# A change to a kernel

A Trainium2 kernel in Tile. Each change is traced through the code before it is run; then its result is given, and at the end why.

## The inputs

From the reference program:

~~~python
D_MODEL = 1024
BATCH = 1
SEQ = 512
DEPTH = 2
DN_HEADS = 8
DN_HEAD_DIM = 128
DN_WIDTH = DN_HEADS * DN_HEAD_DIM
DN_CONV = 4
DN_CHUNK = 64
SWA_Q_HEADS = 16
SWA_KV_HEADS = 2
SWA_HEAD_DIM = 64
SWA_GROUP = SWA_Q_HEADS // SWA_KV_HEADS
SWA_WIDTH = SWA_Q_HEADS * SWA_HEAD_DIM
SWA_KV_WIDTH = SWA_KV_HEADS * SWA_HEAD_DIM
WINDOW = 128
SWA_BLOCK = 128
ROPE_THETA = 500000.0
ROPE_DIM = SWA_HEAD_DIM // 4
D_FF = 2816
FFN_CONV = 3
EPS = 1e-6
IN_SIZES = (3 * DN_WIDTH, DN_WIDTH, DN_HEADS, DN_HEADS, SWA_WIDTH, SWA_KV_WIDTH, SWA_KV_WIDTH, D_MODEL, D_MODEL)
IN_TOTAL = 4 * DN_WIDTH + 2 * DN_HEADS + SWA_WIDTH + 2 * SWA_KV_WIDTH + 2 * D_MODEL
DEPTH_2 = 1
CHUNK = 64
LEFT_CHUNKS = 8
BAND_CHUNKS = LEFT_CHUNKS + 1
BAND = BAND_CHUNKS * CHUNK
N_HEADS = 8
HEAD_DIM = 64
ATTN_WIDTH = N_HEADS * HEAD_DIM
MAX_REL = 128
N_REL = CHUNK + MAX_REL
ATTN_SCALE = 1.0 / math.sqrt(HEAD_DIM)
NEG_INF = -1e30
SSM_WIDTH = 512
SSM_GROUP = 16
SSM_GROUPS = SSM_WIDTH // SSM_GROUP
def setup_inputs(seed=0):
    out = dict(first_inputs(seed))
    for name, value in second_inputs(seed + 1).items():
        if name != "x":
            out[name + "_2"] = value
    return out
def setup_inputs(seed=0):
    import zlib
    import numpy as np
    out = dict(_drawn_inputs(seed))
    spreads = {}
    factors = {'norm_mix': 4.42,
     'dn_norm': 6.836,
     'swa_q_norm': 8.0,
     'swa_k_norm': 8.0,
     'swa_sinks': 4.686,
     'norm_ffn': 2.903,
     'ffn_conv_b': 4.975,
     'norm_gain_2': 8.0,
     'rel_bias_2': 8.0,
     'ssm_a_re_2': 64.0,
     'ssm_a_im_2': 64.0,
     'ssm_log_dt_2': 64.0,
     'ssm_b_re_2': 64.0,
     'ssm_b_im_2': 64.0,
     'ssm_c_re_2': 64.0,
     'ssm_c_im_2': 64.0,
     'b_glu_2': 60.488,
     'gate_bias_2': 45.395,
     'final_gain_2': 7.925}
    for name, (base, spread) in spreads.items():
        noise = np.random.default_rng([zlib.crc32(name.encode()), seed]).standard_normal(out[name].shape)
        drawn = base * np.exp(spread * noise) if base else spread * noise
        out[name] = __import__('jax').numpy.asarray(drawn.astype(out[name].dtype))
    for name, factor in factors.items():
        out[name] = (out[name] * factor).astype(out[name].dtype)
    return out
~~~

## The kernel

This version passes the check below. Parts that the changes do not touch are left out, as marked.

~~~python
from contextlib import ExitStack, contextmanager
import numpy as np
import concourse.bass as bass
import concourse.tile as tile
from concourse import mybir
F32 = mybir.dt.float32
F32R = mybir.dt.float32r
I32 = mybir.dt.int32
AF = mybir.ActivationFunctionType
ALU = mybir.AluOpType
AX = mybir.AxisListType
ADD, SUB, MUL, MAX, MIN = ALU.add, ALU.subtract, ALU.mult, ALU.max, ALU.min
D = 1024
T = 512
DEPTH = 2
NH = 8
# ... lines 17 to 28 stand in the diff
PI2_B = 0.0019350051879882812
PI2_C = 3.019916050561733e-07
RND = 12582912.0
# ... lines 32 to 35 left out
W_GB, W_BG, W_D, W_AR, W_AI, W_DT, W_NG, W_N = 0, 16, 24, 28, 44, 60, 76, 84
V_CONV, V_DNN, V_FC, V_FCB = 0, 96, 97, 97 + 66
V_ADA = V_FCB + 22
# ... lines 39 to 49 stand in the diff
        self.p_raw = pool("raw", 3)
        self.p_hi = pool("whi", 3)
        self.p_lo = pool("wlo", 3)
        self.p_h = pool("h", 2)
        self.p_b4 = pool("b4", 8)
        self.p_qk = pool("qk", 4)
        self.p_t2 = pool("t2", 5)
        self.p_t1 = pool("t1", 3)
        self.p_ts = pool("ts", 2)
        self.p_row = pool("row", 1)
        self.dram = pool("dram", 1, space=bass.MemoryType.DRAM)
        self.mod = [self.dram.tile([1, D], F32, name="mod%d" % i, tag="mod%d" % i, bufs=1) for i in range(2 * DEPTH)]
# ... lines 62 to 69 stand in the diff
    @contextmanager
    def on(self, lane):
        old, self.lane = self.lane, lane
        yield
        self.lane = old
    def b4(self, name, shape=(128, 1024), dt=F32, lane=None):
        lane = lane or self.lane
        return self.p_b4.tile(list(shape), dt, name=name, tag=lane + "4", bufs={"f": 8, "x": 6}[lane])
    def t2(self, name, shape=(128, 512), dt=F32):
        return self.p_t2.tile(list(shape), dt, name=name, tag=self.lane + "2", bufs={"f": 5, "x": 2}[self.lane])
    def t1(self, name, shape=(128, 256), dt=F32):
        return self.p_t1.tile(list(shape), dt, name=name, tag="t1")
    def ts(self, name, n, dt=F32, bufs=None):
        size, bufs = next(c for c in {"f": ((8, 18), (16, 14), (32, 9), (96, 2)), "x": ((8, 18),)}[self.lane] if n <= c[0])
        t = self.p_ts.tile([128, size], dt, name=name, tag=self.lane + "c%d" % size, bufs=bufs)
        return t if n == size else t[:, 0:n]
    def S(self, name, shape=(128, 512), dt=F32):
        return self.pss.tile(list(shape), dt, name=name, tag=self.lane + "s")
    def Gp(self, name, shape=(128, 512)):
        return self.psg.tile(list(shape), F32, name=name, tag="g")
    def tt(self, out, a, b, op, eng=None):
        return (eng or self.V).tensor_tensor(out=out, in0=a, in1=b, op=op)
    def stt(self, out, a, s, b, op0, op1):
        return self.V.scalar_tensor_tensor(out=out, in0=a, scalar=s, in1=b, op0=op0, op1=op1)
    def tsc(self, out, a, s1, op0, s2=None, op1=None):
        if op1 is None:
            return self.V.tensor_scalar(out=out, in0=a, scalar1=s1, scalar2=None, op0=op0)
        return self.V.tensor_scalar(out=out, in0=a, scalar1=s1, scalar2=s2, op0=op0, op1=op1)
    def act(self, out, a, f, **kw):
        return self.A.activation(out, a, f, **kw)
    def mm(self, out, l, r, start=True, stop=True):
        return self.PE.matmul(out, l, r, start=start, stop=stop)
    def tr(self, out, a):
        return self.PE.transpose(out, a, self.ident if a.dtype == F32 else self.ident_r)
    def dump(self, name, ap):
        if name in self.dbg:
            d = self.dbg[name]
            self.SP.dma_start(out=d, in_=ap)
    def setup(self):
# ... lines 109 to 111 left out
        self.SP.dma_start(out=c[:, 0:128], in_=io["cst"][:, 0:128])
# ... lines 113 to 119 left out
        self.V.tensor_copy(self.ones_r, one.broadcast_to([128, 128]))
# ... lines 121 to 124 left out
        self.A.dma_start(out=cc, in_=io["ccol"])
# ... lines 126 to 130 left out
        self.vec = self.const.tile([128, DEPTH, V_N], F32, name="vec")
        self.A.dma_start(out=self.vec, in_=io["vec"])
    def setup_rest(self):
        io = self.io
        self.SP.dma_start(out=self.cst[:, 128:], in_=io["cst"][:, 128:])
        self.ident_r = self.const.tile([128, 128], F32R, name="ident_r")
        self.V.tensor_copy(self.ident_r, self.ident)
        self.tri_r = self.const.tile([128, 128], F32R, name="tri_r")
        self.V.tensor_copy(self.tri_r, self.tri)
        self.mprev_i = self.const.tile([128, 128], I32, name="mprev_i")
        self.SP.dma_start(out=self.mprev_i, in_=io["csti"])
        self.neg = self.const.tile([128, 1], F32, name="neg")
        self.V.memset(self.neg, -1e30)
        self.rows = self.const.tile([128, DEPTH, R_N], F32, name="rows")
        self.SP.dma_start(out=self.rows, in_=io["rowp"].partition_broadcast(128))
        pos = self.const.tile([128, 4], I32, name="pos")
        self.SP.dma_start(out=pos, in_=io["pos"])
        posf = self.const.tile([128, 4], F32, name="posf")
        self.V.tensor_copy(posf, pos)
# ... lines 150 to 169 left out
    def rsqrt(self, out, x, n, scale, eps, name, on_pool=False):
# ... lines 171 to 178 left out
        for _ in range(3):
# ... lines 180 to 183 left out
    def split(self, raw, n, eng=None):
        hi = self.p_hi.tile([128, 1024], F32R, name="whi", tag="whi")
        lo = self.p_lo.tile([128, 1024], F32R, name="wlo", tag="wlo")
        self.act(hi[:, :n], raw[:, :n], AF.Copy)
        self.tt(lo[:, :n], raw[:, :n], hi[:, :n].bitcast(F32), SUB, eng)
        return hi, lo
    def chunk(self, parts, kk, n, eng=None):
# ... lines 191 to 193 left out
        for w in parts:
            c = w.shape[1]
            self.SP.dma_start(out=v[:, :, o:o + c], in_=w.rearrange("(k p) c -> p k c", p=128))
            o += c
        hi, lo = self.split(raw, kk * n, eng)
        self.step()
        return self.views(hi, lo, kk, n)
    @staticmethod
    def views(hi, lo, kk, n):
        f = lambda t: t[:, :kk * n].rearrange("p (k c) -> p k c", k=kk)
        return f(hi), f(lo)
    def gemm_f(self, w, c0, act, consume, ntile=2, parts=None, split=False):
        kt = len(act)
        for g in range(ntile // 2):
            ps = [self.Gp("gf") for _ in range(2)]
            c = c0 + g * 256
            cols = [(c, 256)] if parts is None else [(p, 128) for p in parts]
            m = 2 if (w.tensor.name, c, 0) in self.pre else 4
            groups = [(k0, min(m, kt - k0)) for k0 in range(0, kt, m)]
            def load(k0, n):
                if (w.tensor.name, c, k0) in self.pre:
                    return self.pre.pop((w.tensor.name, c, k0))
                return self.chunk([w[k0 * 128:(k0 + n) * 128, p:p + m] for p, m in cols], n, 256)
            def mms(k0, n, hi, lo, ts):
                for ct in range(2):
                    o = slice(ct * 128, ct * 128 + 128)
                    for k in range(n):
                        ah, al = act[k0 + k]
# ... lines 222 to 228 stand in the diff
                    for a in ch:
                        mms(*a, ts)
            else:
# ... lines 232 to 235 left out
    def gemm_t(self, parts, act, consume, step=2, last=2):
        kt = len(act)
        n = sum(p.shape[1] for p in parts)
        ps = [self.Gp("gt") for _ in range(4)]
        groups = [(k0, min(step, kt - k0)) for k0 in range(0, kt, step)]
        def mms(t, k0, m, hi, lo):
            o = slice(t * 128, t * 128 + 128)
            for k in range(m):
                ah, al = act[k0 + k]
# ... lines 245 to 251 stand in the diff
            if i >= len(groups) - last:
                held.append((k0, m, hi, lo))
                continue
            for t in range(4):
                mms(t, k0, m, hi, lo)
# ... lines 257 to 260 left out
    def later(self, gen, rate=1):
        self.bg.append([gen, rate])
    def step(self):
# ... lines 264 to 267 left out
        if q:
            for _ in range(q[0][1]):
                try:
                    self.whole = next(q[0][0]) == "whole"
                except StopIteration:
                    q.pop(0)
                    break
    def drain(self):
# ... lines 276 to 301 stand in the diff
        for k in range(8):
            raw = self.p_raw.tile([128, 1024], F32, name="raw", tag="raw")
            self.SP.dma_start(out=raw, in_=self.io["w_ada"][l, k * 128:k * 128 + 128, o])
            if k:
                self.stt(acc, raw, self.cc[:, k:k + 1], acc, MUL, ADD)
            else:
                self.tsc(acc, raw, self.cc[:, 0:1], MUL)
            yield
        return acc
    def ada_col(self, l, part, acc, q):
        ps = self.S("ada", (128, 4, 128))
        for f in range(4):
            self.tr(ps[:, f], acc[:, (4 * q + f) * 128:(4 * q + f + 1) * 128])
        d = self.modc[:, l, part // 3, part % 3, 4 * q:4 * q + 4]
        self.V.tensor_reduce(out=d, in_=ps, op=ADD, axis=AX.X)
        c = V_ADA + 8 * part + 4 * q
        self.tt(d, d, self.vec[:, l, c:c + 4], ADD)
        if part % 3 == 1:
            c = V_NORM + 8 * (part // 3) + 4 * q
            self.stt(d, d, 1.0, self.vec[:, l, c:c + 4], ADD, MUL)
    def mod_cols(self, l, parts):
        for p in parts:
            acc = yield from self.ada_acc(l, p)
            for q in range(2):
                self.ada_col(l, p, acc, q)
            yield
    def mod_gate(self, l, part):
        acc = yield from self.ada_acc(l, part)
        hi, lo = self.split(acc, D)
        r, b = acc[0:1], acc[64:65]
        self.G.dma_start(out=b, in_=self.io["b_ada"][l:l + 1, part * D:part * D + D])
        for h in range(2):
            ps = self.S("ada")
            o = slice(h * 512, h * 512 + 512)
            self.mm(ps[0:1], self.ones_r[:, 0:1], hi[:, o], start=True, stop=False)
# ... lines 337 to 340 left out
        self.G.dma_start(out=self.mod[2 * l + part // 3], in_=r)
# ... lines 342 to 344 left out
        self.G.dma_start(out=a, in_=src.partition_broadcast(128))
# ... lines 346 to 354 left out
        self.G.tensor_scalar(out=s, in0=ss[:, 0:1], scalar1=ss[:, 1:2], scalar2=EPS, op0=ADD, op1=ADD)
        self.tt(s, s, self.mhalf[:, 0:1], ALU.pow, self.G)
        return s
    def norm_half(self, xn, t, q, a, b, h):
        ps = self.S("ntr", (128, 4, 128))
# ... lines 360 to 362 left out
        for f in range(4):
            c = slice(4 * q + f, 4 * q + f + 1)
            if f % 2:
                self.act(v[:, f], ps[:, f], AF.Identity, scale=a[:, c], bias=0.0 if b is None else b[:, c])
            elif b is None:
# ... lines 368 to 371 left out
        hi, lo = h[0][:, q * 4:q * 4 + 4, o], h[1][:, q * 4:q * 4 + 4, o]
        self.act(hi, v, AF.Copy)
        self.tt(lo, v, hi.bitcast(F32), SUB)
# ... lines 375 to 380 left out
    def first_norm(self, x0):
# ... lines 382 to 385 left out
        for t in range(4):
            m = self.b4("xm", lane="f")
            self.act(m, xs[t], AF.Square, accum_out=ss[:, t:t + 1])
# ... lines 389 to 391 left out
        def apply(q, acc):
            f2 = slice(2 * q, 2 * q + 2)
            with self.on("x"):
                ps = self.S("ada", (128, 2, 2))
            for part in range(2):
# ... lines 397 to 404 stand in the diff
                ps = self.S("ntr", (128, 2, 2, 128))
                v = self.t2("xn", (128, 2, 2, 128))
                for f in range(2):
                    for i in range(2):
                        self.tr(ps[:, f, i], xs[t + i][:, (2 * q + f) * 128:(2 * q + f) * 128 + 128])
                for f in range(2):
                    a, b = (self.modc[:, 0, 0, i, 2 * q + f:2 * q + f + 1] for i in (1, 0))
                    if f or q < 3:
                        self.act(v[:, f], ps[:, f], AF.Identity, scale=a, bias=b)
# ... lines 414 to 416 left out
                hi, lo = (x[:, f2, o].rearrange("p f (t c) -> p f t c", t=2) for x in h)
                self.act(hi, v, AF.Copy)
                self.tt(lo, v, hi.bitcast(F32), SUB)
        last = None
        for q in range(4):
            acc = self.t2("acc", (128, 2, 256))
            for k2 in range(4):
                raw = self.b4("wa", (128, 2, 2, 256), lane="x")
                for j in range(2):
                    k = 2 * k2 + j
                    self.SP.dma_start(out=raw[:, j], in_=self.io["w_ada"][0, k * 128:k * 128 + 128, 0:2 * D]
                                      .rearrange("p (a c) -> p a c", a=2)[:, :, q * 256:q * 256 + 256])
                    if k:
                        self.stt(acc, raw[:, j], self.cc[:, k:k + 1], acc, MUL, ADD)
                    else:
                        self.tsc(acc, raw[:, j], self.cc[:, 0:1], MUL)
                    if q and k == 2:
                        apply(q - 1, last)
            for c in (1024, 0):
                self.pre[w.tensor.name, c, 2 * q] = self.chunk([w[q * 256:q * 256 + 256, c:c + 256]], 2, 256, self.G)
            last = acc
        apply(3, last)
# ... lines 439 to 442 left out
    def conv(self, l, ps, ti, out):
        w = lambda j: self.vec[:, l, V_CONV + ti * 4 + j:V_CONV + ti * 4 + j + 1]
        acc = self.t2("cacc")
        self.act(acc, ps, AF.Copy, scale=w(3))
        for j in (2, 1, 0):
            s = 3 - j
            self.stt(acc[:, s:], ps[:, 0:T - s], w(j), acc[:, s:], MUL, ADD)
        th = self.t2("cth")
        self.act(th, acc, AF.Tanh, scale=0.5)
        self.stt(out, th, 1.0, acc, ADD, MUL)
    def dn_scalars(self, l, hact):
# ... lines 454 to 464 left out
        self.SP.dma_start(out=self.kvd, in_=kv.rearrange("p a h t d -> p a (h t d)"))
# ... lines 466 to 470 left out
        self.V.reciprocal(z, z)
# ... lines 472 to 483 left out
        ps = self.S("gsc", (128, 3, 32))
# ... lines 485 to 494 left out
        self.dn = dict(g=[v(a.bitcast(F32)) for a in g2], beta=v(bt), egc=v(e[:, 0:32]), edec=v(e[:, 32:64]), egl=v(e[:, 64:96]), neg=v(ne))
        self.dump("dn_g", x)
        self.dump("dn_e", e)
    def decays(self, b):
        dn, hs = self.dn, slice(2 * b, 2 * b + 2)
        rg = [self.b4("rg", (128, 8, 128), F32R) for _ in range(2)]
# ... lines 501 to 511 left out
    def delta_front(self, l, b, hact):
# ... lines 513 to 516 left out
        qk = [self.p_qk.tile([128, 2, T], F32, name="qk", tag="qk") for _ in range(2)]
# ... lines 518 to 521 left out
        def take(which):
            def f(h, ps):
                self.conv(l, ps, (8, 0)[which] + 2 * b + h, qk[h][:, which])
                tp = self.S("qktr", (128, 4, 128))
                for c in range(4):
                    self.tr(tp[:, c], qk[h][:, which, c * 128:c * 128 + 128])
                for c in range(4):
                    self.act(junk, tp[:, c], AF.Square, accum_out=s4[:, which, h, c:c + 1])
                if which == 0:
                    kr = self.t2("kraw", (128, 4, 128))
                    self.act(kr, tp, AF.Copy)
                    kps.append(kr)
# ... lines 534 to 572 left out
    def delta_z(self, l, b, hact):
        w = self.io["w_in"][l]
        sz = []
        def take_z(h, ps):
# ... lines 577 to 580 left out
            sz.append(z)
        self.gemm_f(w, 3072 + 256 * b, hact, take_z)
        return sz
# ... lines 584 to 591 stand in the diff
        for c in range(4):
            o = slice(c * 128, c * 128 + 128)
            kq = None
# ... lines 595 to 619 left out
            if c < 3:
                ns = self.p_t1.tile([128, 2, 128], F32, name="st", tag="st", bufs=2)
                for h in range(2):
                    if c:
                        self.stt(ns[:, h], st[:, h], dn["egl"][:, 2 * b + h, c:c + 1], os[:, 1, h], MUL, ADD)
                    else:
                        self.V.tensor_copy(ns[:, h], os[:, 1, h])
# ... lines 627 to 636 left out
        for h in range(2):
            for c in range(4):
                u = 4 * h + c
                self.act(junk, ot[:, h, c], AF.Square, accum_out=os_[:, u:u + 1])
# ... lines 641 to 643 left out
        self.rsqrt(orr, s2, 8, 1.0 / 128, EPS, "on")
        self.tt(orr, orr, sig, MUL)
        v3 = lambda a: a.rearrange("p (h t) -> p h t", h=2)
# ... lines 647 to 654 stand in the diff
                self.tr(tp[:, c], ot[:, h, c])
            of = self.t2("of")
            self.stt(of, tp.rearrange("p a b -> p (a b)"), self.vec[:, l, V_DNN:V_DNN + 1], sz[h], MUL, MUL)
            self.G.dma_start(out=odn[:, 2 * b + h], in_=of)
            yield
    def substitute(self, ua):
        s1 = lambda n, shape: self.p_t1.tile(list(shape), F32, name=n, tag="s1", bufs=5)
        nd = self.dram.tile([8, 8, 16, 16], F32, name="nd", tag="nd", bufs=2)
        for b in range(8):
            o = slice(b * 16, b * 16 + 16)
            self.SP.dma_start(out=nd[:, b].rearrange("u j i -> j u i"), in_=ua[o, :, 0, o])
        pn = s1("pn", (64, 16, 16))
        self.SP.dma_start(out=pn, in_=nd.rearrange("u b j i -> (u b) j i"))
# ... lines 668 to 671 left out
        for i in range(1, 16):
            tmp = s1("xt", (64, 16, 16))[:, :i, :i]
            self.tt(tmp, x.rearrange("p j c -> p c j")[:, :i, :i], pn[:, :i, i].unsqueeze(1).broadcast_to([64, i, i]), MUL)
            self.V.tensor_reduce(out=x[:, i, 0:i], in_=tmp, op=ADD, axis=AX.X)
        xd = self.dram.tile([8, 8, 16, 16], F32, name="xd", tag="xd", bufs=2)
        self.SP.dma_start(out=xd.rearrange("u b i c -> (u b) i c"), in_=x)
        xq = s1("xq", (128, 8, 16))
        self.SP.dma_start(out=xq, in_=xd.rearrange("u b i c -> (b i) u c"))
        return xq
    def inverse(self, ua, xq):
# ... lines 682 to 697 left out
        for o in halves:
            self.V.transpose(out=v2(wf[:, o]), in_=v2(xf[:, o]))
        ps = self.S("yps", (128, 8, 32))
# ... lines 701 to 708 left out
        ps = self.S("zps", (128, 8, 32))
# ... lines 710 to 718 left out
        for o in halves:
            self.V.transpose(out=v2(wf[:, o]), in_=v2(xf[:, o]))
# ... lines 721 to 760 left out
    def norm_rope(self, x, a, n, t0, wrow, scale, eng=None):
# ... lines 762 to 765 left out
        self.V.tensor_reduce(out=ss.rearrange("p (a n) -> p a n", a=a), in_=sq, op=ADD, axis=AX.X)
# ... lines 767 to 776 left out
        for i, (u, v) in enumerate(((x1, cs), (x2, sn), (x2, cs), (x1, sn))):
            self.tt(tmp[:, i], u, v, MUL, eng)
        self.tt(x1, tmp[:, 0], tmp[:, 1], SUB, eng)
        self.tt(x2, tmp[:, 2], tmp[:, 3], ADD, eng)
# ... lines 781 to 783 left out
        self.G.dma_start(out=k.rearrange("p t h d -> p (t h d)"), in_=self.kvd[:, 0, n])
        v = self.p_t1.tile([128, 4, 64], F32, name="swv", tag="st", bufs=2)
        self.G.dma_start(out=v.rearrange("p t d -> p (t d)"), in_=self.kvd[:, 1, n])
# ... lines 787 to 804 left out
    def swa_front(self, l, g, hact):
        q = [self.b4("swq", (128, 2, 8, 64)) for _ in range(2)]
# ... lines 807 to 813 left out
    def swa_chain(self, l, g, q2, osd):
# ... lines 815 to 832 left out
        for t in range(4):
            p = self.b4("pp", (128, 8, 128))
            mx, nm, den = self.ts("smx", 8), self.ts("snm", 8), self.ts("sden", 8)
            k0 = max(t - 1, 0)
            for i in range(4):
# ... lines 838 to 844 left out
                self.V.copy_predicated(cur, self.mprev_i.unsqueeze(1).broadcast_to([128, 2, 128]), prev)
                h = slice(2 * i, 2 * i + 2)
                self.V.tensor_reduce(out=mx[:, h], in_=cur, op=MAX, axis=AX.X)
                self.stt(nm[:, h], mx[:, h], -1.0, nsink[:, h], MUL, MIN)
                for j in range(2):
                    n = 2 * i + j
                    self.act(p[:, n], cur[:, j], AF.Exp, bias=nm[:, n:n + 1], accum_out=den[:, n:n + 1])
# ... lines 852 to 854 left out
            es = self.ts("ses", 8)
            self.tt(es, sink, nm, ADD)
            self.act(es, es, AF.Exp)
            self.tt(den, den, es, ADD)
            self.V.reciprocal(den, den)
# ... lines 860 to 867 stand in the diff
                tp = self.S("ptr", (128, 4, 128))
                for j in range(4):
                    self.tr(tp[:, j], p[:, 4 * i + j])
# ... lines 871 to 875 left out
            ops = self.S("pvo", (128, 4, 128))
            for i, pt in enumerate((pc, pv) if t else (pc,)):
                for e in range(2):
                    self.mm(ops[64 * e:64 * e + 64], sv[:, t - i], pt[:, e::2, :], start=i == 0, stop=i == min(t, 1))
            ot = self.t2("osw", (128, 4, 128))
            self.act(ot, ops, AF.Copy)
            self.G.dma_start(out=osd[:, 4 * g:4 * g + 4, t * 128:t * 128 + 128], in_=ot)
            yield
    def mixing(self, l, xin, xout, hact):
# ... lines 885 to 891 left out
        def run_out(i):
            while i not in ch:
                yield
            yield from self.delta_out(l, i, ch[i], zs[i], odn)
        for op in SEQ.split():
# ... lines 897 to 899 left out
            elif k == "C":
                self.chain(run_chain(i))
            elif k == "Z":
                zs[i] = self.delta_z(l, i, hact)
            elif k == "O":
                self.chain(run_out(i), True)
            elif k == "Q":
# ... lines 907 to 914 left out
        def reload(src, lanes):
            act = []
            for i in range(4):
                hi, lo = (self.b4(n, (128, 2, T), F32R, lanes[i]) for n in ("rhi", "rlo"))
                r = self.p_raw.tile([128, 1024], F32, name="raw", tag="raw")
                r = r.rearrange("p (j t) -> p j t", j=2)
                self.SP.dma_start(out=r, in_=src[:, 2 * i:2 * i + 2])
                self.act(hi, r, AF.Copy)
                self.tt(lo, r, hi.bitcast(F32), SUB)
                act += [(hi[:, j], lo[:, j]) for j in range(2)]
            return act
        mb = [self.p_qk.tile([128, 2, T], F32, name="mb", tag="qk") for _ in range(4)]
# ... lines 927 to 930 left out
        mv = [self.p_qk.tile([128, 4, T], F32, name="mv", tag="ua", bufs=2) for _ in range(2)]
# ... lines 932 to 952 left out
    def load_x(self, xin, lane, eng=None):
# ... lines 954 to 959 left out
    def add(self, w, act, xs, g=None, done=None):
        ss = [self.ts("nss", 2) for _ in range(4)]
        for c in range(2):
            o = slice(c * 512, c * 512 + 512)
            def f(t, ps):
                m = self.p_t2.tile([128, 512], F32, name="xm", tag="sz", bufs=3)
                x = xs[t][:, o]
                if g is not None:
                    self.tt(m, ps, g[:, o], MUL)
                    self.tt(x, x, m, ADD)
                else:
                    self.stt(x, ps, 0.25, x, MUL, ADD)
                if done:
                    self.act(m, x, AF.Square, scale=D ** -0.5, accum_out=ss[t][:, c:c + 1])
                    if c and t:
                        done(t - 1, ss[t - 1])
            self.gemm_t([w[:, o]], act, f, last=2 + c)
        if done:
            done(3, ss[3])
    def residual(self, w, act, xs, xout, g, a, b):
        h = self.new_h()
        def done(t, ss):
# ... lines 982 to 985 left out
    def ffn(self, l, hact, xin, xout):
# ... lines 987 to 998 left out
        def up(k, n):
            s, gs = [], []
            def fa(j, ps):
                i = k + j
                wc = lambda m: self.vec[:, l, V_FC + 3 * i + m:V_FC + 3 * i + m + 1]
                acc = self.t2("facc")
# ... lines 1005 to 1049 left out
        self.SP.dma_start(out=w, in_=self.io["vec2"])
# ... lines 1051 to 1195 left out
    def ssm(self, us, yd):
# ... lines 1197 to 1201 left out
        def table(q, i, n=2):
            t = self.p_qk.tile([128, 2, 4, 128], F32, name="stb", tag="qk")
            self.SP.dma_start(out=t[:, 0:n].rearrange("p i a b -> p i (a b)"), in_=self.park[q][:, i:i + n])
            return t
        def states(q):
            u = self.p_t2.tile([128, 4, 128], F32, name="su", tag="sz", bufs=3)
            self.SP.dma_start(out=u, in_=ud[q * 128:q * 128 + 128].rearrange("(a p) (r m) -> (p r) a m", p=32, r=4))
# ... lines 1209 to 1211 left out
            for i in range(2):
# ... lines 1213 to 1215 left out
                bu.append(ps)
            d0 = self.t2("sd0", (128, 4, 128))
            self.V.tensor_copy(d0, self.mag4[:, 4 * q:4 * q + 4].unsqueeze(2).broadcast_to([128, 4, 128]))
            self.G.memset(d0[:, :, 0:1], 0.0)
            a2, b2, h2 = (self.b4(n, (128, 2, 4, 128)) for n in ("sa", "sb", "sh"))
            for i in range(2):
# ... lines 1222 to 1225 left out
                self.V.tensor_tensor_scan(out=f(b), data0=f(d0), data1=f(a), initial=0.0, op0=MUL, op1=ADD)
# ... lines 1227 to 1241 left out
            self.act(y, yp, AF.Copy)
            self.G.dma_start(out=yd[q * 128:q * 128 + 128].rearrange("(a p) (s m) -> (p s) a m", p=32, s=4), in_=y)
        st = {}
# ... lines 1245 to 1256 stand in the diff
        kT = [self.b4("bk", (128, 2, T), F32R) for _ in range(2)]
        def take(i, ps):
            for e in range(2):
# ... lines 1260 to 1272 left out
    def band_chain(self, j, qT, kT, v, sz, out):
        io = self.io
        rel = self.b4("rel", (128, 2, 512))
        self.SP.dma_start(out=rel, in_=io["relb"][:, 2 * j:2 * j + 2])
        self.G.memset(rel[0:64, :, 448:512], -1e30)
        with self.on("f"):
            ops = self.S("bo", (128, 4, 128))
        for t in range(4):
# ... lines 1281 to 1283 left out
            for e in range(2):
# ... lines 1285 to 1291 left out
                self.V.tensor_reduce(out=mx, in_=p[:, :n], op=MAX, axis=AX.X)
                self.tsc(mx, mx, -1.0, MUL)
                self.act(p[:, :n], p[:, :n], AF.Exp, bias=mx, accum_out=den)
                self.V.reciprocal(den, den)
                self.tsc(p[:, :n], p[:, :n], den, MUL)
# ... lines 1297 to 1304 stand in the diff
                    self.tr(tp[:, k], p[:, k * 128:k * 128 + 128])
                pt = self.p_t2.tile([128, 4, 128], F32, name="bpt", tag="sz", bufs=3)
                self.act(pt[:, :nk], tp[:, :nk], AF.Copy)
                pts.append(pt)
                yield
            for k in range(nk):
                for e in range(2):
                    h = 2 * j + e
                    self.mm(ops[64 * e:64 * e + 64, t], v[k // 2][:, k % 2, h * 64:h * 64 + 64], pts[e][:, k], start=k == 0, stop=k == t)
            yield
        g = self.t2("bg")
        self.tt(g, ops.rearrange("p a b -> p (a b)"), sz, MUL)
        self.pair(g, out, j % 2)
    def second(self, hact, xin, out):
        io = self.io
        w = io["w_in_2"][0]
        us = [self.b4("us", (128, 2, T)) for _ in range(2)]
# ... lines 1322 to 1325 left out
        v = [self.b4("bv", (128, 2, 512)) for _ in range(2)]
        self.gemm_t([w[:, 1024:1536]], hact, lambda t, ps: self.act(v[t // 2][:, t % 2], ps, AF.Copy))
        def silus(c0, store):
            def f(j, ps):
                th = self.t2("zth")
                self.act(th, ps, AF.Tanh, scale=0.5)
                self.stt(store[:, j], th, 1.0, ps, ADD, MUL)
            self.gemm_f(w, c0, hact, f, ntile=4)
        def gate(part, i, th):
            def f(j, ps):
                k = 8 * part + 2 * i + j
                self.act(th[:, j], ps, AF.Tanh, scale=0.5, bias=self.gbh[:, k:k + 1])
# ... lines 1338 to 1342 left out
        ao = [[self.b4("bao", (128, 2, T), F32R, "x") for _ in range(2)] for _ in range(2)]
        for j in range(4):
# ... lines 1345 to 1348 left out
            for i in ((), (0, 1), (2, 3), ())[j]:
                ms.append(self.p_qk.tile([128, 2, T], F32, name="ms", tag="qk"))
                gate(0, i, ms[i])
        mt = [self.b4("mt", (128, 2, T)) for _ in range(4)]
# ... lines 1353 to 1355 left out
        gy = [[self.b4("gy", (128, 2, T), F32R) for _ in range(2)] for _ in range(2)]
        for j in range(4):
            y = self.t2("ssy")
            self.SP.dma_start(out=y, in_=yd[j * 128:j * 128 + 128])
# ... lines 1360 to 1368 left out
        go = [[self.b4("go", (128, 2, T), F32R, "x") for _ in range(2)] for _ in range(2)]
        gact = self.four(gy)
        for i in range(2):
            ga = []
            def fa(j, ps):
# ... lines 1374 to 1376 left out
                ga.append(a)
            def fb(j, ps):
                k = 4 + 2 * i + j
                th = self.t2("gth")
                self.act(th, ps, AF.Tanh, scale=0.5, bias=self.gbh[:, W_BG + k:W_BG + k + 1])
# ... lines 1382 to 1398 left out
        def done(t, ss):
            rs = self.norm_scale(ss)
            for q in range(2):
# ... lines 1402 to 1404 left out
                self.SP.dma_start(out=out[t][:, o], in_=y)
        self.add(io["w_out_2"][0], self.acts(mh), xs, None, done)
# ... lines 1407 to 1428 left out
def layout(i):
# ... lines 1430 to 1432 left out
    vec = []
    for l in range(DEPTH):
        cv = np.asarray(i["dn_conv"][l]).reshape(4, 24, 128).transpose(2, 1, 0).reshape(128, 96)
        fc = np.asarray(i["ffn_conv"][l]).reshape(3, NFF, 128).transpose(2, 1, 0).reshape(128, 3 * NFF)
        vec.append(np.concatenate([cv, cols(i["dn_norm"][l]), fc, cols(i["ffn_conv_b"][l]),
                                   cols(i["b_ada"][l]), cols(i["norm_mix"][l]), cols(i["norm_ffn"][l])], 1))
    o["vec"] = np.ascontiguousarray(np.stack(vec, 1))
# ... lines 1440 to 1455 left out
def build(ctx, tc, io, out):
# ... lines 1457 to 1461 left out
    xd = [[n.dram.tile([128, D], F32, name="x%d_%d" % (s, t), tag="x%d_%d" % (s, t), bufs=1) for t in range(4)] for s in range(4)]
    for l in range(DEPTH):
# ... lines 1464 to 1469 stand in the diff
    import concourse.bacc as bacc
    from concourse.bass_utils import run_bass_kernel_spmd
# ... lines 1472 to 1476 left out
    for name, a in arrays.items():
        feed[f"in_{name}_dram"] = a
        io[name] = nc.dram_tensor(f"in_{name}_dram", a.shape, mybir.dt.from_np(a.dtype), kind="ExternalInput").ap()
    out = nc.dram_tensor("out_0_dram", (1, T, D), F32, kind="ExternalOutput").ap()
# ... lines 1481 to 1485 left out
~~~

## The check

Each version is built for the chip and then run in the instruction-level simulator with its race detector on. The run must end, and the outputs must be finite and agree with the reference within bounds. A version can fail by a data race, a semaphore race, a deadlock, NaN or inf, wrong values, a read of memory that it has not written, or a refusal by the build. The simulator fills memory that was never written with NaN and refuses most reads of bytes that still belong to an earlier tile. Tile gives a tile its slot at its first write; tiles of one tag take their slots in the order in which the code first writes them, while other ready work may be reordered; a deadlock over slots is found when the kernel is built.

## Change 1, to the kernel above

~~~diff
--- before.py
+++ after.py
@@ -17,12 +17,6 @@
 FF = 2816
 NFF = FF // 128
 EPS = 1e-6
-PACE = 4
-GAP = 6
-OGAP = 8
-WGAP = 1
-SGAP = 7
-BGAP = 3
 SEQ = "F0 C0 F1 Z0 O0 C1 F2 Z1 O1 C2 Q0 Z2 O2 W0 F3 C3 Q1 Z3 O3 W1"
 PI2 = 6.283185307179586
 PI2_A = 6.28125
@@ -39,11 +33,250 @@
 V_NORM = V_ADA + 48
 V_N = V_NORM + 16
 R_QN, R_KN, R_SINK, R_ALOG, R_DTB, R_N = 0, 64, 128, 144, 152, 160
+PE_HZ, GAP_R, GAP_F = 2.39, 13.0, 4.0
+DVE_E, ACT_E, POOL_E, SP_E, PE_E = "DVE", "ACT", "POOL", "SP", "PE"
+class Op:
+    __slots__ = ("n", "eng", "name", "call", "dur", "tail", "dep", "succ", "left", "ready", "tiles", "need", "prio", "start", "mode", "bytes")
+class Eng:
+    def __init__(self, rec, key, eng):
+        self._rec, self._key, self._eng = rec, key, eng
+    def __getattr__(self, name):
+        f = getattr(self._eng, name)
+        return lambda *a, **k: self._rec.add(self._key, name, f, a, k)
+def free_of(ap):
+    n = 1
+    for s, c in ap.ap[1:]:
+        n *= c
+    return n
+class Recorder:
+    def __init__(self, tc):
+        self.tc, self.ops, self.acc, self.tile_of, self.bias = tc, [], {}, {}, 0
+        self.ap_type = None
+    def engine(self, key, eng):
+        return Eng(self, key, eng)
+    def region(self, ap):
+        t = ap.tensor
+        name = t.name
+        space = str(ap.space)
+        if bass.MemoryType.PSUM in space:
+            return name, t, (0, 1, 0, 1)
+        dims = list(ap.ap)
+        off = ap.offset
+        if "SB" in space:
+            pitch = dims[0][0]
+            p0, f0 = off // pitch, off % pitch
+            hi = f0 + sum(s * (c - 1) for s, c in dims[1:]) + 1
+            return name, t, (p0, p0 + dims[0][1], f0, hi)
+        pitch = 1
+        for c in list(t.shape)[1:]:
+            pitch *= c
+        span = sum(s * (c - 1) for s, c in dims if s % pitch == 0) // pitch
+        inner = sum(s * (c - 1) for s, c in dims if s % pitch)
+        p0, f0 = off // pitch, off % pitch
+        if f0 + inner < pitch:
+            return name, t, (p0, p0 + span + 1, f0, f0 + inner + 1)
+        return name, t, (p0, p0 + span + 1 + (f0 + inner) // pitch, 0, pitch)
+    def cost(self, key, name, out, ins, k):
+        if name == "dma_start":
+            n = max(free_of(out) * out.ap[0][1], 1) * 4
+            return (700 if key == POOL_E else 60), n
+        if key == PE_E:
+            r, l = ins[1], ins[0]
+            n = free_of(r)
+            if name == "transpose":
+                return 109 if l.dtype == F32 else 84, 0
+            if r.dtype == F32R:
+                return n / PE_HZ + GAP_R, 0
+            m = free_of(l)
+            if m <= 32:
+                return max(4 * n / PE_HZ / 4, 14), 0
+            if m <= 64:
+                return max(2 * n / PE_HZ, 107) + 2 * GAP_F, 0
+            return max(4 * n / PE_HZ, 212) + 2 * GAP_F, 0
+        n = max([free_of(out)] + [free_of(a) for a in ins])
+        psum = bass.MemoryType.PSUM in str(out.space) or any(bass.MemoryType.PSUM in str(a.space) for a in ins)
+        if key == ACT_E:
+            return 175 + 0.87 * n + (200 if k.get("accum_out") is not None else 0), 0
+        if key == POOL_E:
+            if name == "memset":
+                return 150 + 0.8 * n, 0
+            if name in ("tensor_scalar", "tensor_copy"):
+                return 300 + 3.0 * n, 0
+            return 330 + 2.1 * n, 0
+        if name in ("tensor_tensor", "scalar_tensor_tensor", "copy_predicated", "tensor_reduce", "transpose", "select"):
+            return 110 + 1.16 * n, 0
+        if name == "tensor_tensor_scan":
+            return 150 + 2.8 * n, 0
+        if name == "reciprocal":
+            return 120 + 1.16 * n, 0
+        return (130 + 1.1 * n if psum else 130 + 0.62 * n), 0
+    def add(self, key, name, f, a, k):
+        o = Op()
+        out = k.get("out", a[0] if a else None)
+        outs = [x for x in (out, k.get("accum_out")) if x is not None]
+        ins = [x for x in list(a[0 if "out" in k else 1:]) + [v for n, v in k.items() if n not in ("out", "accum_out")] if hasattr(x, "tensor")]
+        o.n, o.eng, o.name, o.call = len(self.ops), key, name, (f, a, k)
+        o.dur, o.bytes = self.cost(key, name, out, ins, k)
+        o.tail = 170 if key == PE_E else 60
+        o.mode = None
+        if key == PE_E:
+            size = lambda m: 32 if m <= 32 else 64 if m <= 64 else 128
+            o.mode = size(free_of(ins[0])), size(ins[0].ap[0][1])
+        o.dep, o.succ, o.tiles = {}, [], []
+        o.prio = o.n + self.bias
+        if name == "copy_predicated":
+            ins.append(out)
+        for write, aps in ((False, ins), (True, outs)):
+            for ap in aps:
+                nm, t, r = self.region(ap)
+                sp = str(ap.space)
+                on = bass.MemoryType.PSUM in sp or "SB" in sp
+                if not on and getattr(t, "kind", "") == "ExternalInput":
+                    continue
+                if on and not any(x is t for x in o.tiles):
+                    if nm not in self.tile_of:
+                        self.tile_of[nm] = t
+                    t = self.tile_of[nm]
+                    if not any(x.name == nm for x in o.tiles):
+                        o.tiles.append(t)
+                es = self.acc.setdefault(nm, [])
+                keep = []
+                for e in es:
+                    p, w, (a0, a1, b0, b1) = e
+                    hit = a0 < r[1] and r[0] < a1 and b0 < r[3] and r[2] < b1
+                    if hit and (w or write) and p is not o:
+                        o.dep[p.n] = p
+                    if not (write and hit and p is not o and r[0] <= a0 and a1 <= r[1] and r[2] <= b0 and b1 <= r[3]):
+                        keep.append(e)
+                keep.append((o, write, r))
+                self.acc[nm] = keep
+        self.ops.append(o)
+        return o
+    def plan(self):
+        import heapq
+        ops = self.ops
+        for o in ops:
+            o.left = len(o.dep)
+            o.ready = 0.0
+            for p in o.dep.values():
+                p.succ.append(o)
+        uses, order, bufs = {}, {}, {}
+        for o in ops:
+            o.need = []
+            for t in o.tiles:
+                nm = t.name
+                if nm not in uses:
+                    uses[nm] = 0
+                    tag = t.tag
+                    order.setdefault(tag, []).append(nm)
+                    bufs[tag] = t.bufs or t.tag_meta.bufs
+                    o.need.append((tag, len(order[tag]) - 1))
+                uses[nm] += 1
+        freed = {g: [0.0] * b for g, b in bufs.items()}
+        turn = {g: 0 for g in bufs}
+        parked = {}
+        last_end = {}
+        engines = (PE_E, DVE_E, ACT_E, POOL_E, SP_E)
+        future = {e: [] for e in engines}
+        avail = {e: [] for e in engines}
+        clock = {e: 0.0 for e in engines}
+        dma_free = 0.0
+        mode = (128, 128)
+        count = 0
+        def offer(o):
+            while o.need:
+                tag, k = o.need[-1]
+                if turn[tag] != k or not freed[tag]:
+                    parked.setdefault(tag, {})[k] = o
+                    return
+                t = heapq.heappop(freed[tag])
+                turn[tag] += 1
+                o.ready = max(o.ready, t)
+                o.need.pop()
+                wake(tag)
+            heapq.heappush(future[o.eng], (o.ready, o.prio, o.n))
+        def wake(tag):
+            q = parked.get(tag)
+            if q and freed[tag] and turn[tag] in q:
+                offer(q.pop(turn[tag]))
+        for o in ops:
+            if not o.left:
+                offer(o)
+        seq = []
+        import collections
+        while count < len(ops):
+            best = None
+            for e in engines:
+                t = clock[e]
+                if avail[e]:
+                    s = t
+                elif future[e]:
+                    s = max(t, future[e][0][0])
+                else:
+                    continue
+                if best is None or s < best[0]:
+                    best = (s, e)
+            if best is None:
+                raise RuntimeError("no plan: slots %s" % {g: (turn[g], len(order[g]), sorted(parked.get(g, {}))[:3]) for g in turn if parked.get(g)})
+            s, e = best
+            fe, av = future[e], avail[e]
+            while fe and fe[0][0] <= s:
+                r, p, n = heapq.heappop(fe)
+                heapq.heappush(av, (p, n))
+            p, n = heapq.heappop(av)
+            o = ops[n]
+            o.start = s
+            d = o.dur
+            if e == PE_E:
+                if o.mode != mode:
+                    d += 110
+                    mode = o.mode
+            end = s + d
+            clock[e] = end
+            done = end + o.tail
+            if o.name == "dma_start":
+                dma_free = max(dma_free, end) + o.bytes / 230.0
+                done = max(dma_free, end) + (2300 if e == SP_E else 2600)
+            count += 1
+            seq.append(o)
+            for t in o.tiles:
+                nm = t.name
+                uses[nm] -= 1
+                last_end[nm] = max(last_end.get(nm, 0.0), done)
+                if not uses[nm]:
+                    heapq.heappush(freed[t.tag], last_end[nm])
+                    wake(t.tag)
+            for q in o.succ:
+                q.left -= 1
+                lat = 0.0 if q.eng == e == PE_E else 0.0 if q.eng == e and o.name != "dma_start" else 0.0
+                when = end if (q.eng == e and o.name != "dma_start") else done
+                q.ready = max(q.ready, when)
+                if not q.left:
+                    offer(q)
+        self.end = max(clock.values())
+        return seq
+    def emit(self, seq):
+        info = mybir.DependencyInfo(mybir.DependencyClass.NoSync, mybir.DependencyReason.DATA)
+        last, seen = {}, set()
+        for o in seq:
+            f, a, k = o.call
+            i = f(*a, **k).ins
+            after = [o.eng]
+            for t in o.tiles:
+                if t.name not in seen:
+                    seen.add(t.name)
+                    after.append("slots " + t.tag)
+            for p in dict.fromkeys(last[g] for g in after if g in last):
+                self.tc.add_manual_dep(i, p, info, reason="plan")
+            for g in after:
+                last[g] = i.name
 class Net:
     def __init__(self, ctx, tc, io, dbg=None):
         self.tc, self.nc, self.io, self.dbg = tc, tc.nc, io, dbg or {}
         nc = tc.nc
-        self.V, self.A, self.G, self.PE, self.SP = nc.vector, nc.scalar, nc.gpsimd, nc.tensor, nc.sync
+        rec = self.rec = Recorder(tc)
+        self.V, self.A, self.G = rec.engine(DVE_E, nc.vector), rec.engine(ACT_E, nc.scalar), rec.engine(POOL_E, nc.gpsimd)
+        self.PE, self.SP = rec.engine(PE_E, nc.tensor), rec.engine(SP_E, nc.sync)
         def pool(name, bufs, **kw):
             return ctx.enter_context(tc.tile_pool(name=name, bufs=bufs, **kw))
         self.const = pool("const", 1)
@@ -62,8 +295,6 @@
         self.modc = self.const.tile([128, DEPTH, 2, 2, 8], F32, name="modc")
         self.bg, self.bg2, self.open2, self.whole = [], [], False, True
         self.hold, self.pre = 0, {}
-        self.sides = []
-        self.chains, self.credit, self.pace = [], 0, PACE
         self.psg = pool("psg", 4, space=bass.MemoryType.PSUM)
         self.pss = pool("pss", 2, space=bass.MemoryType.PSUM)
         self.lane = "f"
@@ -222,7 +453,6 @@
                         self.mm(ps[ct][:, ts], hi[:, k, o], ah[:, ts], start=k0 + k == 0, stop=False)
                         self.mm(ps[ct][:, ts], hi[:, k, o], al[:, ts], start=False, stop=False)
                         self.mm(ps[ct][:, ts], lo[:, k, o], ah[:, ts], start=False, stop=k0 + k == kt - 1)
-                        self.tick(3)
             if split and m == 4:
                 ch = [(k0, n, *load(k0, n)) for k0, n in groups]
                 for ts in (slice(0, 256), slice(256, 512)):
@@ -245,7 +475,6 @@
                 self.mm(ps[t][:, :n], ah[:, o], hi[:, k], start=k0 + k == 0, stop=False)
                 self.mm(ps[t][:, :n], ah[:, o], lo[:, k], start=False, stop=False)
                 self.mm(ps[t][:, :n], al[:, o], hi[:, k], start=False, stop=k0 + k == kt - 1)
-                self.tick(3)
         held = []
         for i, (k0, m) in enumerate(groups):
             hi, lo = self.chunk([p[k0 * 128:(k0 + m) * 128, :] for p in parts], m, n)
@@ -276,26 +505,11 @@
         while self.bg:
             self.step()
     def chain(self, gen, side=False):
-        (self.sides if side else self.chains).append(gen)
-    def advance(self, gens, gen):
         with self.on("x"):
-            try:
-                next(gen)
-            except StopIteration:
-                gens.remove(gen)
-    def stage(self):
-        if self.chains:
-            self.advance(self.chains, self.chains[0])
-        for g in list(self.sides):
-            self.advance(self.sides, g)
-    def tick(self, n):
-        self.credit += n
-        while self.credit >= self.pace:
-            self.credit -= self.pace
-            self.stage()
+            for _ in gen:
+                pass
     def flush(self):
-        while self.chains or self.sides:
-            self.stage()
+        pass
     def ada_acc(self, l, part):
         acc = self.p_row.tile([128, 1024], F32, name="acc", tag="acc", bufs=1)
         o = slice(part * D, part * D + D)
@@ -397,8 +611,7 @@
                 for f in range(2):
                     self.mm(ps[:, part, f:f + 1], acc[:, part, f * 128:f * 128 + 128], self.ones[:, 0:1])
             d = self.modc[:, 0, 0, :, f2]
-            self.tc.keep_in_program_order(
-                self.tt(d, ps, self.vec[:, 0, V_ADA:V_ADA + 16].rearrange("p (a k) -> p a k", a=2)[:, :, f2], ADD))
+            self.tt(d, ps, self.vec[:, 0, V_ADA:V_ADA + 16].rearrange("p (a k) -> p a k", a=2)[:, :, f2], ADD)
             d = d[:, 1]
             self.stt(d, d, 1.0, self.vec[:, 0, V_NORM + 2 * q:V_NORM + 2 * q + 2], ADD, MUL)
             for t in (0, 2):
@@ -584,8 +797,6 @@
     def delta_chain(self, l, b, qk, ua, kd, vk, sig):
         dn = self.dn
         xq = self.substitute(ua)
-        for _ in range(GAP):
-            yield
         tt_ = yield from self.inverse(ua, xq)
         ot = self.b4("ot", (128, 2, 4, 128))
         st = None
@@ -647,8 +858,6 @@
         self.tt(ot, ot, v3(orr).unsqueeze(3).broadcast_to([128, 2, 4, 128]), MUL, self.G)
         return ot
     def delta_out(self, l, b, ot, sz, odn):
-        for _ in range(OGAP):
-            yield
         for h in range(2):
             tp = self.S("otr", (128, 4, 128))
             for c in range(4):
@@ -860,8 +1069,6 @@
             for i, e in enumerate((self.V, self.G)):
                 h = slice(4 * i, 4 * i + 4)
                 self.tt(p[:, h], p[:, h], den[:, h].unsqueeze(2).broadcast_to([128, 4, 128]), MUL, e)
-            for _ in range(WGAP):
-                yield
             pc = self.b4("pc", (128, 8, 128))
             pv = self.b4("pv", (128, 8, 128)) if t else None
             for i in range(2):
@@ -1245,12 +1452,9 @@
         for n in range(5):
             if n < 4:
                 st[n] = states(n)
-                for _ in range(SGAP):
-                    yield
             if n:
                 outputs(n - 1, *st.pop(n - 1))
-                for _ in range(SGAP):
-                    yield
+            yield
     def band_front(self, j, hact):
         w = self.io["w_in_2"][0]
         qT = self.b4("bq", (128, 2, T), F32R)
@@ -1297,8 +1501,6 @@
                 ps.append(p)
                 yield
             pts = []
-            for _ in range(BGAP):
-                yield
             for p in ps:
                 tp = self.S("bt", (128, 4, 128))
                 for k in range(nk):
@@ -1464,6 +1666,7 @@
         h = n.mixing(l, x0 if l == 0 else xd[1], xd[2 * l], n.acts(h))
         h = n.ffn(l, n.acts(h), xd[2 * l], xd[2 * l + 1])
     n.second(n.acts(h), xd[3], [out[t * 128:t * 128 + 128] for t in range(4)])
+    n.rec.emit(n.rec.plan())
 _BIG = ["w_ada", "b_ada", "w_in", "w_dn_out", "w_swa_out", "w_o", "w_up", "w_down",
         "w_in_2", "w_glu_2", "w_attn_out_2", "w_ssm_out_2", "w_out_2", "final_gain_2"]
 def kernel(**inputs):
~~~

### Trace

1. Hunks, in diff order.
   - The constants `PACE`, `GAP`, `OGAP`, `WGAP`, `SGAP` and `BGAP` go.
   - New classes `Op`, `Eng` and `Recorder` arrive, with `region`, `cost`, `add`, `plan` and `emit`.
   - `Net.__init__` wraps the five engines in `Eng`; `sides`, `chains`, `credit` and `pace` go.
   - `gemm_f` and `gemm_t` lose `self.tick(3)`.
   - `chain` runs its generator to the end; `flush` becomes `pass`; `advance`, `stage` and `tick` go.
   - `apply` loses `keep_in_program_order`.
   - Delay yields go in `delta_chain`, `delta_out`, `swa_chain` and `band_chain`; `ssm` keeps one yield per trip.
   - `build` ends with `n.rec.emit(n.rec.plan())`.
   - No tile shape, tag or `bufs` changes. Issue order changes everywhere.

2. Removed names. Is any still read in printed code? `self.tick` stood in `mms` twice, and both are removed. `self.chains` was used in `stage` and `flush`, both gone. The gap constants stood in the removed loops only. Left-out lines cannot be checked for these names.

3. Eager chains. Can a generator spin for ever? `run_out` has `while i not in ch: yield`, and `for _ in gen: pass` would never leave it if `ch[i]` were filled later. `SEQ` is "F0 C0 F1 Z0 O0 C1 F2 Z1 O1 C2 Q0 Z2 O2 W0 F3 C3 Q1 Z3 O3 W1". O0 follows C0 and Z0, O1 follows C1 and Z1, O2 follows C2 and Z2, and O3 follows C3 and Z3. W0 follows Q0, and W1 follows Q1. Each loop exits at its first test, provided the left-out body of `run_chain` stores `ch[i]`, as `ch[i]` in `run_out` implies. `ssm` makes five trips: n=0 stores `st[0]`; n=2 stores `st[2]` and pops `st[1]`; n=4 only pops `st[3]`.

4. Does the lane stay right? `chain` enters `self.on("x")` once around the loop, and each `advance` formerly entered it around each `next`. `band_chain` switches to "f" only for `ops`, with no yield inside. Tiles therefore keep their tags.

5. Which operands does `add` see? `tt`, `stt` and `tsc` pass `out=`, so `ins` takes all positionals plus the other keywords. `activation(out, a, f, bias=nm, accum_out=den)` has `a[0]` as output, `accum_out` as a second write, and the bias as a read. `transpose(out, a, ident)` gives ins of two, so `ins[1]` exists in `cost`. `memset` has no ins, and `n` comes from `out`. `copy_predicated` preserves old data in `cur`, and `ins.append(out)` covers that. An accumulating matmul reads its bank without saying so, but it also writes it, and write against write is a hit.

6. Do regions miss an overlap?
   - PSUM returns `(0, 1, 0, 1)`, so every access to a tile meets every other unless both read. Partial sums under one start flag stay in recorded order, including the `split` halves 0:256 and 256:512 of one bank.
   - SBUF takes `off // pitch` with `dims[0][0]` as the pitch, and a bounding span of positive steps. The printed bitcasts are F32R to F32, the same size.
   - DRAM `nd` is [8, 8, 16, 16], pitch 2048. The write of `nd[:, b]` has offset 256b, steps 16, 2048 and 1, span 7 and inner 255. For b=0 it is columns 0 to 255, for b=4 1024 to 1279, for b=7 1792 to 2047, on rows 0 to 7. The merged read "(u b) j i" has step 256 with count 64, inner 16383, so the fallback gives rows 0 to 7 and all columns. All eight writes are hit.
   - `partition_broadcast` has step 0, and 0 % pitch adds nothing to the span.

7. Can dropping entries lose an order? An entry is left out of `keep` only where the new write's box covers it, and in that case `hit and (w or write)` has already made it a predecessor. A strided write may cover a box without touching every byte, but a later reader still depends on that write, and through it on the older one. Order survives transitively.

8. Is `seq` a legal order? `offer` is called at first for ops with `left` 0, and afterwards only when the last predecessor has been appended to `seq`. So a pair that `add` records as conflicting always appears in recorded order, whatever the cost guesses say. For such a pair wrong durations affect speed only.

9. Can the planner run out of slots? `turn[tag] != k` forces first touches in recorded order. Take the earliest unscheduled op: its predecessors are done, and every earlier tile of its tag has had its turn. Its slot can be missing only if `bufs` earlier tiles all have later uses in recorded order. An op with two needs holds the first while parked, but the same argument still finds the earliest op runnable. So a plan exists whenever plain recorded order fits.

10. Does recorded order fit? Running C0 whole before F1 releases its tiles sooner than interleaving did. "sz" has 3: Z0 takes two, O0 reads both at once, and Z1 comes later. "x4" has 6: `ot` of C0 lasts to O0, before C1. In `band_chain`, `bpt` takes two of the 3 "sz" slots per t, freed after the matmuls of that t. `ops` takes one of two "fs" banks. Where `ssm` and the band chains are started is left out; printed holds only shrink.

11. `freed` is keyed by tag alone, so would equal tags in two pools collide? The printed tags "raw", "whi", "qk", "ua", "f4", "x4", "f2", "sz", "t1", "st", "s1", "acc", "fs", "xs" and "g" each stay in one pool. Default tags in left-out lines are unseen.

12. Emission. Each call is made in `seq` order, with edges to the previous op on its engine and the previous first touch of its tag. All edges point backwards in `seq`, so they form no cycle. `seq` frees a tile only after all its uses, so the builder's releases also fit it. The edges are NoSync, so is data visibility lost? They only add order; real dependencies are still traced at `f(*a, **k)`, in an order that keeps every conflict that `add` records. The Trainium skill's PSUM page says two engines on one bank and quadrant collide, reads with reads included; the recorder leaves two reads unordered, but the builder serialises any same-bank pair of engines within a tensor.

13. The removed `keep_in_program_order` around the `modc` add: can that instruction slip? It writes `d`, and the following `stt` and the `Identity` activations read it, which are region hits. The DVE chain in `emit` also fixes its place.

14. Does anything use an engine call's result as an instruction? The one printed use was that wrapper, now gone. `Op.__slots__` holds every attribute set, `start` and `bytes` included. Heap ties end at `n`, so no `Op` is compared.

15. Weighing. No lost order, cycle or unwritten read was found. The riskiest new access is a DRAM round trip such as `nd`, closed by `return name, t, (p0, p0 + span + 1 + (f0 + inner) // pitch, 0, pitch)`. Slot deadlock is closed by `if turn[tag] != k or not freed[tag]`. Remaining doubt lies in handle attributes (`t.tag`, `t.tag_meta`, unique names) and left-out calls; a failure there would be a refusal or a slot deadlock. The forecast is a pass.

Verdict before the run: it passes the check (chance of passing: 75 in 100).

### Result

The version deadlocked.

~~~text
DeadlockException: Deadlock detected!
Tile wa_150 (needed by I-4072, InstDMACopy from kernel.py::263) is waiting for a slot of tag 'x4' of pool 'b4' (bufs=6); all of that tag's slots are held by sh_3463, sh_3472, sh_3485, sh_3498, wa_141, wa_142.
If the tiles on a line above must be live at the same time, raise bufs= for their tag or give some of them another tag.
  line 1684, in kernel: with tile.TileContext(nc) as tc:
~~~

## Trying a fix

The message has two tiles `wa` and four tiles `sh` filling the 6 slots of 'x4', while `wa_150` waits. `sh` comes from `ssm`, recorded long after `first_norm`, so some write of each `sh` was emitted far too early. In `plan`, `o.need.append(...)` gates only a tile's first recorded op. `add` orders SBUF ops only where their boxes meet, so a write to another part of the tile can have neither need nor predecessor. A left-out memset of part of `sh` is likely that write. The second DMA into `raw[:, j]` is a printed case. Step 9 missed this. Every op on a tile must follow its gated first op; adding that in `plan`, before `o.left` is counted, covers all tiles and keeps the slot order.

~~~diff
--- before.py
+++ after.py
@@ -156,5 +156,10 @@
         import heapq
         ops = self.ops
+        first = {}
         for o in ops:
+            for t in o.tiles:
+                p = first.setdefault(t.name, o)
+                if p is not o:
+                    o.dep[p.n] = p
             o.left = len(o.dep)
             o.ready = 0.0
~~~

Now no op reaches `seq` before the first op of each on-chip tile it uses, so emitted tiles never exceed the planned slots. The new edges point backwards in recorded order and make no cycle. The tighter gates may expose a recorded order that does not fit, raising "no plan". DRAM tags such as "nd" remain outside the planner's slots, and unprinted calls could hide another fault. The first cause fits the message well; a pass is more likely than not. Chance of passing: 70 in 100.

The patched version passed the check.

The run confirms, in the simulator and not on a chip, that gating later ops cures the deadlock. The memset on `sh` was a guess at left-out lines and stays untested. "Every op on a tile must follow its gated first op" is too strong: the slot's grant suffices, so the patch over-orders the plan, which now holds the second `raw[:, j]` load until the first is planned as done. "covers all tiles" is false: DRAM tiles never enter `o.tiles`.

## Why change 1 failed

By the check's statement, Tile gives a slot at the real first write, whichever op that is. A planner's count of free slots is Tile's count only if nothing on a tile is emitted before its planned grant. Before the change the calls reached Tile directly, in the order in which the code writes them, with no second count of the slots to agree with.

On a chip. The build stops while the instructions are being ordered, so no program exists and nothing reaches a chip.

The trace in hindsight. Step 9 went wrong: "`turn[tag] != k` forces first touches in recorded order". It forces only the op recorded first; the trace assumed that op is also scheduled first. Step 8 proves order for conflicting pairs alone, and two writes to disjoint halves of one SBUF tile are not such a pair.

Step 6 even worked out eight disjoint writes of one tile, `nd[:, b]` (a DRAM tile, which `add` keeps out of `o.tiles`), without asking which of several such writes to an SBUF tile carries the slot.

Step 12's "the builder's releases also fit it" fails for the same reason: a tile can be opened in `seq` before its planned slot is taken. Step 15 repeated step 9 as the line that closes slot deadlock. In the patched version, the edge from each tile's first op supplies what step 9 took for granted. Step 2 slips without effect: `chain` used `self.chains` too, and `flush` stays, with `pass` as its body.

To carry over. When a change reorders instructions with its own slot model, check that every op touching a tile waits for that tile's slot, not only the op recorded first; test it on tiles filled by several independent writes.
